# A change to a kernel

A Trainium2 kernel in raw Bass. Each change is traced through the code before it is run; then its result is given, and at the end why.

## The inputs

From the reference program:

~~~python
D_MODEL = 1024
BATCH = 1
SEQ = 256
DEPTH = 2
DEC_BATCH = 8
DEC_SEQ = 8
PAST_LEN = 1024
PAGE_SIZE = 128
HEAD_DIM = 64
ATTN_W = D_MODEL // 2
N_Q_HEADS = ATTN_W // HEAD_DIM
N_KV_HEADS = N_Q_HEADS // 4
Q_GROUP = N_Q_HEADS // N_KV_HEADS
KV_W = N_KV_HEADS * HEAD_DIM
WINDOW = 128
BLOCK = 128
ROT_DIM = HEAD_DIM // 4
ROPE_THETA = 500000.0
SSM_W = D_MODEL - ATTN_W
SSM_GROUP_CH = 16
N_SSM_GROUPS = SSM_W // SSM_GROUP_CH
SSM_STATE = 64
DT_MIN = 1e-3
DT_MAX = 1e-1
MIX_W = ATTN_W + SSM_W
IN_W = ATTN_W + 2 * KV_W + ATTN_W + 2 * SSM_W
SPLIT_IDX = (ATTN_W, ATTN_W + KV_W, ATTN_W + 2 * KV_W, 2 * ATTN_W + 2 * KV_W,
             2 * ATTN_W + 2 * KV_W + SSM_W)
EPS = 1e-6
NEG_INF = -1e30
kernel_name = "hymba_swa_sink_s5_adaln_step"
~~~

The reference program's inputs, by name, type and shape:

~~~text
x_prompt: float32 [1, 256, 1024]
x_sample: float32 [8, 8, 1024]
cache_k: float32 [2, 8, 128, 2, 64]
cache_v: float32 [2, 8, 128, 2, 64]
state_ssm_re: float32 [2, 8, 32, 64]
state_ssm_im: float32 [2, 8, 32, 64]
c_prompt: float32 [1, 1024]
c_sample: float32 [8, 1024]
norm_g: float32 [2, 1024]
w_ada: float32 [2, 1024, 3072]
b_ada: float32 [2, 3072]
w_in: float32 [2, 1024, 2304]
attn_sinks: float32 [2, 8]
ssm_a_re: float32 [2, 32, 64]
ssm_a_im: float32 [2, 32, 64]
ssm_log_dt: float32 [2, 32]
ssm_b_re: float32 [2, 32, 64, 16]
ssm_b_im: float32 [2, 32, 64, 16]
ssm_c_re: float32 [2, 32, 16, 64]
ssm_c_im: float32 [2, 32, 16, 64]
ssm_d: float32 [2, 32, 16]
w_glu: float32 [2, 512, 512]
b_glu: float32 [2, 512]
w_out: float32 [2, 1024, 1024]
final_g: float32 [1024]
~~~

## The kernel

This version passes the check below. Parts that the changes do not touch are left out, as marked.

~~~python
from contextlib import ExitStack
import numpy as np
import concourse.bass as bass
from concourse import mybir
from concourse.alu_op_type import AluOpType as ALU
F32 = mybir.dt.float32
F32R = mybir.dt.float32r
ACT = mybir.ActivationFunctionType
AX = mybir.AxisListType
P = 128
D = 1024
KT = D // P
DEPTH = 2
SEQ = 256
NB = 8
T = 8
NS = NB * T
TOK = SEQ + NS
J = TOK // T
JP = SEQ // T
HD = 64
NQ = 4
KV = 2
WIN = 128
IN_W = 2304
COL_K, COL_V, COL_ZA, COL_U, COL_ZS = 512, 640, 768, 1280, 1792
NI = 16
GC = 16
NST = 64
G = 2 * NI
MT = 4
PAST = 1024
EPS = 1e-6
NEG = -1e30
CT = 1 + NB
SCALE = HD ** -0.5
ROT = HD // 4
GELU_A = 0.044715
GELU_B = 0.7978845608028654
TWO_PI = 6.283185307179586
PI_1, PI_2 = 6.28125, 0.0019350051879882812
PI_3 = TWO_PI - PI_1 - PI_2
PI_SAFE = 3.1415925
ROUND = 12582912.0
C_ID, C_ROT, C_COS, C_SIN = 0, 128, 256, 576
C_MP, C_MS, C_SEL, C_END = 896, 1152, 1536, 1664
S_G, S_BADA, S_BGLU, S_D, S_SINKP, S_SINKS = 0, 8, 32, 36, 40, 48
S_A8R, S_A8I, S_A16R, S_A16I, S_END = 50, 66, 98, 114, 146
ROWS_L = 40
AC = 512
ADA_SS, ADA_GATE = (0, 2, 1, 3), (4, 5)
AROW = 32
UNITS = ([f"ss{m}" for m in range(16)] + [f"u{m}" for m in range(4)] + [f"q{m}" for m in range(4)]
         + ["k", "v"] + [f"za{m}" for m in range(4)] + [f"zs{m}" for m in range(4)]
         + ["glu0", "glu1"] + [f"gate{m}" for m in range(8)] + [f"out{m}" for m in range(8)])
RAW = 4
SPLIT = [u for u in UNITS if not u.startswith(("ss", "gate"))]
HL = 2
DMAS = {u: 2 if u[0] == "q" or u[:2] == "za" else 3 if u.startswith("out") else 1 for u in UNITS}
PROJ_JOBS = ([f"u{m}" for m in range(4)] + [f"q{m}" for m in range(4)] + ["k"]
             + [f"za{m}" for m in range(4)] + [f"zs{m}" for m in range(4)]
             + [f"glu{m}" for m in range(4)] + [f"out{m}" for m in range(8)])
FIRST_PROJ_JOBS = ["BT0", "BT1", "sinks"]
FIRST_JOBS = (["cT", "rowsT"] + [f"CT{n}" for n in range(4)]
              + [f"xT{k}" for k in range(KT)])
WORK_JOBS = (["rms"] + [x for c in ADA_SS for x in (f"am{c}", f"at{c}")]
             + ["WB0", "WB1", "rope0", "WB2", "WB3", "rope1", "WB4", "WB5", "rope2", "WB6", "WB7",
                "rope3", "v", "rope4", "h0", "kcT0", "kcT1"]
# ... lines 69 to 73 left out
LAST_JOBS = ["rmsF"] + [f"yT{n}" for n in range(6)]
def constants():
# ... lines 76 to 79 left out
    pos = np.concatenate([np.arange(SEQ), np.tile(PAST + np.arange(T), NB)]).astype(np.float32)
# ... lines 81 to 103 left out
    def __init__(self, banks, filled, emptied, first, layer, last):
        self.banks, self.n = banks, len(banks)
        self._filled, self._emptied = filled, emptied
        self.first, self.layer, self.last = first, layer, last
    def _at(self, l, job):
        n = self.n
        of = [sum(1 for q in range(len(x)) if q % n == b) for x in (self.first, self.layer) for b in range(n)]
        if job in self.layer:
            q = self.layer.index(job)
            return q % n, of[q % n] + l * of[n + q % n] + q // n
        if job in self.first:
            q = self.first.index(job)
            return q % n, q // n
        q = self.last.index(job)
        return q % n, of[q % n] + DEPTH * of[n + q % n] + q // n
    def bank(self, job):
        for x in (self.first, self.layer, self.last):
            if job in x:
                return self.banks[x.index(job) % self.n]
    def room(self, l, job):
        b, k = self._at(l, job)
        return self._emptied[b], k
    def ready(self, l, job):
        b, k = self._at(l, job)
        return self._filled[b], k + 1
    def taken(self, l, job):
        b, k = self._at(l, job)
        return self._emptied[b], k + 1
    def filled(self, job):
        return self._filled[self._at(0, job)[0]]
    def emptied(self, job):
        return self._emptied[self._at(0, job)[0]]
class Steps:
    def __init__(self, eng, sem):
        self.eng, self.sem, self.n = eng, sem, 0
    def add(self, ins):
        self.n += 1
        ins.then_inc(self.sem, 1)
    def wait(self):
        self.eng.wait_ge(self.sem, self.n)
    def restart(self):
        if self.n:
            self.wait()
        self.eng.sem_clear(self.sem)
        self.n = 0
def slot_of(unit):
    return UNITS.index(unit) % RAW
def loads_at(l, unit):
    s = slot_of(unit)
    own = [u for u in UNITS if slot_of(u) == s]
    return l * (16 * sum(DMAS[u] for u in own)) + 16 * sum(DMAS[u] for u in own[:own.index(unit) + 1])
def uses_at(l, unit):
    return l * (len(UNITS) // RAW) + UNITS.index(unit) // RAW + 1
def build(nc, a, out):
    ctx = ExitStack()
    with ctx:
        def sb(name, shape, dt=F32):
            return ctx.enter_context(nc.sbuf_tensor(name, shape, dt))
        def sem(name):
            return ctx.enter_context(nc.semaphore(name))
        banks = [ctx.enter_context(nc.psum_tensor(f"bank{b}", [P, 512], F32)) for b in range(8)]
        const = sb("const", [P, C_SEL])
        ident = const[:, C_ID:C_ID + P]
# ... lines 167 to 172 left out
        xT = sb("xT", [P, KT, TOK])
# ... lines 174 to 178 left out
        sq = ez
        sqsum = sb("sqsum", [P, TOK])
        rstd = sb("rstd", [P, 2, TOK])
        u_sb = sb("u_sb", [P, MT, T, J])
        U = sb("U", [P, G, J])
        HY = sb("HY", [P, 2 * NI * J])
        Hst = HY[:, :].rearrange("p (r i j) -> p r i j", r=2, i=NI)
        Ysb = HY[:, 0:G * J].rearrange("p (g j) -> p g j", g=G)
        R1 = sb("R1", [P, 4096])
# ... lines 188 to 194 left out
        xin = R2[:, 0:3 * D].rearrange("p (n d) -> p n d", n=3)
        WBt = R2[:, :].rearrange("p (i r q) -> p i r q", i=NI, r=2)
        PT = R2[:, 0:3072].rearrange("p (n v q) -> p n v q", n=3, v=KV)
# ... lines 198 to 210 left out
        Bsb = sb("Bsb", [P, DEPTH, 2, NI, GC])
# ... lines 212 to 226 left out
        small = sb("small", [P, DEPTH, S_END])
        cur = sb("cur", [P, S_END])
        hbglu = sb("hbglu", [P, MT])
        fing = sb("fing", [P, KT])
        cT = sb("cT", [P, KT, AROW])
# ... lines 232 to 238 left out
        Bbar = sb("Bbar", [P, 2, NI, GC])
        crow = R3[0:CT, 0:D]
        cexp = R3[0:CT, D:2 * D]
        rowsP = R1[0:2 * ROWS_L + KT, 0:P]
        rowsS = R1[0:3 * DEPTH * NI, P:2 * P]
        ldt = R1[0:DEPTH * NI, 2 * P:2 * P + 2]
        sel = R1[0:NQ, 330:330 + P]
        sinkc = R1[0:NQ, 320:324]
        Braw = R1[0:2 * DEPTH * NI, 512:512 + 2048]
        Craw = Gm[:, :, :, :, :].rearrange("p r i t c -> p (r i t c)")[:, 0:2048].rearrange(
            "p (n t d q) -> p n t d q", n=2 * DEPTH, t=4, d=2)
        rowsT = HY[:, 0:224]
        W = DEPTH * NI
        zz = HY[:, 256:256 + 20 * W].rearrange("p (n w) -> p n w", n=20)
        u_dram = nc.dram_tensor("u_turn", [G, GC, T, J], F32, kind="Internal").ap()
        y_dram = nc.dram_tensor("y_turn", [G, GC, T, J], F32, kind="Internal").ap()
# ... lines 255 to 257 left out
        const_in, cond_in, x_in, small_in, bc_in = (sem(n) for n in
                                                     ("const_in", "cond_in", "x_in", "small_in", "bc_in"))
# ... lines 260 to 264 left out
        proj = Ring(banks[0:3], [sem(f"proj_filled{b}") for b in range(3)],
                    [sem(f"proj_emptied{b}") for b in range(3)], FIRST_PROJ_JOBS, PROJ_JOBS, [])
        work = Ring(banks[3:8], [sem(f"work_filled{b}") for b in range(5)],
                    [sem(f"work_emptied{b}") for b in range(5)], FIRST_JOBS, WORK_JOBS, LAST_JOBS)
        dve_step, act_step, pool_step = sem("dve_step"), sem("act_step"), sem("pool_step")
        silu_c, silu_r = sem("silu_c"), sem("silu_r")
        sinks_in = sem("sinks_in")
# ... lines 272 to 276 left out
        sq_done, sq_added = sem("sq_done"), sem("sq_added")
# ... lines 278 to 294 left out
        def _(sp):
            def one_layer(l):
                return slice(l, l + 1) if isinstance(l, int) else bass.ds(l, 1)
# ... lines 298 to 328 left out
            def caches(l):
                own = one_layer(l)
                sp.dma_start(kc, a["cache_k"][own].rearrange("o b w v d -> w (o b) (v d)")).then_inc(cache_in, 16)
                for r, name in enumerate(("state_ssm_re", "state_ssm_im")):
                    src = a[name][own].rearrange("o b (i h) p -> (o b i) (h p)", h=2)
                    sp.dma_start(h0[:, r, :], src).then_inc(h0_in, 16)
                for name, dst in (("cache_k", out[6]), ("cache_v", out[7])):
                    sp.dma_start(dst[own, :, 0:WIN - T].rearrange("o b w v d -> (o b) (w v d)"),
                                 a[name][own, :, T:WIN].rearrange("o b w v d -> (o b) (w v d)")
                                 ).then_inc(cache_copied, 16)
            def skew(l):
                sp.wait_ge(zeros_set, 2)
                sp.wait_ge(*work.taken(l, "K3"))
                for s in range(T):
                    for h in range(2):
                        dst = Toep[s * GC:(s + 1) * GC, h::2, s * GC:P]
                        sp.dma_start(dst, Ksb[h * GC:(h + 1) * GC, :, 0:P - s * GC]).then_inc(skew_in, 16)
            def cached_values(l):
                sp.wait_ge(*work.ready(l, "y3"))
                sp.dma_start(vc, a["cache_v"][one_layer(l)].rearrange("o b w v d -> w (o b) (v d)"))\
                    .then_inc(vcache_in, 16)
            def first_units(l):
                for unit in UNITS[:RAW]:
                    load(l, unit)
            def rest_of_layer(l):
                for unit in UNITS[RAW:]:
                    load(l, unit)
                    if unit == "gate4":
                        cached_values(l)
                    if unit == "v":
                        caches(l)
                    if unit == "zs1":
                        skew(l)
            first_units(0)
            with sp.Fori(0, DEPTH - 1) as l:
                rest_of_layer(l)
                first_units(l + 1)
            rest_of_layer(DEPTH - 1)
            sp.wait_ge(cache_copied, DEPTH * 32)
        @block.tensor
        def _(pe):
            def mm(out_, lhsT, rhs, start, stop, free=False):
                return nc.tensor.matmul(out_, lhsT, rhs, start=start, stop=stop, skip_group_check=free)
            pe.wait_ge(const_in, 16)
            pe.wait_ge(silu_r, 1)
            b = work.bank("cT")
            for k in range(KT):
                ins = nc.tensor.transpose(b[:, k * CT:(k + 1) * CT], cexp[:, k * P:(k + 1) * P], ident[0:CT, 0:CT])
            ins.then_inc(work.filled("cT"), 1)
            b = work.bank("rowsT")
            pe.wait_ge(small_in, 16 * (7 * DEPTH + 1))
            pe.wait_ge(ldt_wide, 1)
            nc.tensor.transpose(b[:, 0:2 * ROWS_L + KT], rowsP, ident[0:2 * ROWS_L + KT, 0:2 * ROWS_L + KT])
            nc.tensor.transpose(b[:, P:P + 3 * W], rowsS, ident[0:3 * W, 0:3 * W]).then_inc(work.filled("rowsT"), 1)
            b = proj.bank("sinks")
            pe.wait_ge(sinks_in, 48)
            mm(b[:, 0:DEPTH * KV], sel, sinkc, True, True).then_inc(proj.filled("sinks"), 1)
            pe.wait_ge(bc_in, 16 * 12)
            for n in range(2):
                b = proj.bank(f"BT{n}")
                for c in range(8):
                    src = Braw[:, n * 8 + c:2048:GC]
                    ins = nc.tensor.transpose(b[:, c * 64:(c + 1) * 64], src, ident[0:64, 0:64])
                ins.then_inc(proj.filled(f"BT{n}"), 1)
            for n in range(4):
                pe.wait_ge(*work.room(0, f"CT{n}"))
                b = work.bank(f"CT{n}")
                for t in range(4):
                    ins = nc.tensor.transpose(b[:, t * P:(t + 1) * P],
                                              Craw[:, n, t].rearrange("p d q -> p (d q)"), ident)
                ins.then_inc(work.filled(f"CT{n}"), 1)
            pe.wait_ge(x_in, 32)
            for k in range(KT):
                pe.wait_ge(*work.room(0, f"xT{k}"))
                b = work.bank(f"xT{k}")
                for n, rows in enumerate((P, P, NS)):
                    ins = nc.tensor.transpose(b[:, n * P:n * P + rows], xin[0:rows, n, k * P:(k + 1) * P],
                                              ident[0:rows, 0:rows])
                ins.then_inc(work.filled(f"xT{k}"), 1)
            def sum_squares(l, job, layers):
                pe.wait_ge(*work.room(l, job))
                pe.wait_ge(sq_added, layers * KT)
                pe.wait_ge(mean_set, 3)
                mm(work.bank(job)[:, 0:TOK], mean[:, :], sqsum[:, :], True, True).then_inc(work.filled(job), 1)
            def modulation(l, kind, x):
                c = (ADA_SS if kind == "ss" else ADA_GATE)[x]
                pe.wait_ge(*work.room(l, f"am{c}"))
                b = work.bank(f"am{c}")
                for n in range(4):
# ... lines 418 to 425 left out
                pe.wait_ge(*work.taken(l, f"am{c}"))
                pe.wait_ge(*work.room(l, f"at{c}"))
                for q in range(4):
                    ins = nc.tensor.transpose(work.bank(f"at{c}")[:, q * P:(q + 1) * P], arow[:, q * P:(q + 1) * P],
                                              ident)
                    if q == 0:
                        ins.then_inc(used[s], 1)
                ins.then_inc(work.filled(f"at{c}"), 1)
            def split_passes(out_, unit, k, cols, rhs_k, first, last, moving=None):
                s = SPLIT.index(unit) % HL
                hi, lo = w_hi[:, s, cols], w_lo[:, s, cols]
                mm(out_, hi, h_hi[:, rhs_k, :], first, False)
                mm(out_, hi, h_lo[:, rhs_k, :], False, False)
                return mm(out_, lo, h_hi[:, rhs_k, :], False, last)
            def project(l, job):
                s = slot_of(job)
                pe.wait_ge(used[s], uses_at(l, job))
                pe.wait_ge(*proj.room(l, job))
                for k in range(KT):
                    ins = split_passes(proj.bank(job)[:, 0:TOK], job, k, slice(k * P, (k + 1) * P), k,
                                       k == 0, k == KT - 1)
                ins.then_inc(proj.filled(job), 1)
            def project_two(l, jobs):
                for job in jobs:
                    pe.wait_ge(used[slot_of(job)], uses_at(l, job))
                    pe.wait_ge(*proj.room(l, job))
                for k in range(KT):
                    pe.wait_ge(h_ready, l * KT + k + 1)
                    for job in jobs:
                        ins = split_passes(proj.bank(job)[:, 0:TOK], job, k, slice(k * P, (k + 1) * P), k,
                                           k == 0, k == KT - 1)
                        if k == KT - 1:
                            ins.then_inc(proj.filled(job), 1)
            def rope(l, n):
                job = f"rope{n}"
                pe.wait_ge(*work.room(l, job))
                pe.wait_ge(*proj.taken(l, f"q{n}" if n < 4 else "k"))
                mm(work.bank(job)[:, 0:TOK], rot, qraw[:, n % 2, :], True, True).then_inc(work.filled(job), 1)
            def turn_B(l, n):
                job, r, q = f"WB{n}", n % 2, n // 2
                pe.wait_ge(*work.room(l, job))
                pe.wait_ge(wb_ready, l * 8 + n + 1)
                b = work.bank(job)
                for i in range(4):
                    ins = nc.tensor.transpose(b[:, i * P:(i + 1) * P], WBq[:, n % 2, i, :], ident)
                ins.then_inc(work.filled(job), 1)
            def values(l):
                pe.wait_ge(used[slot_of("v")], uses_at(l, "v"))
                pe.wait_ge(*work.room(l, "v"))
                b, s = work.bank("v"), SPLIT.index("v") % HL
                for n, t0 in enumerate((0, P, TOK - P)):
                    for k in range(KT):
                        o, cols, toks = b[:, n * P:(n + 1) * P], slice(k * P, (k + 1) * P), slice(t0, t0 + P)
                        mm(o, h_hi[:, k, toks], w_hi[:, s, cols], k == 0, False)
                        mm(o, h_lo[:, k, toks], w_hi[:, s, cols], False, False)
                        ins = mm(o, h_hi[:, k, toks], w_lo[:, s, cols], False, k == KT - 1)
                ins.then_inc(work.filled("v"), 1)
            with pe.Fori(0, DEPTH) as l:
# ... lines 484 to 660 left out
                for m in range(8):
                    unit = f"out{m}"
                    pe.wait_ge(used[slot_of(unit)], uses_at(l, unit))
                    pe.wait_ge(*proj.room(l, unit))
                    for k in (4, 5, 6, 7, 0, 1, 2, 3):
                        if m == 0:
# ... lines 667 to 672 left out
            for n in range(6):
                job, tile, half = f"yT{n}", n // 2, n % 2
                rows = P if tile < 2 else NS
                pe.wait_ge(*work.room(DEPTH, job))
                for q in range(4):
                    ins = nc.tensor.transpose(work.bank(job)[0:rows, q * P:(q + 1) * P],
# ... lines 679 to 681 left out
        def _(act):
            step = Steps(act, act_step)
            fn = nc.scalar.activation
            act.dma_start(crow[0:1, :], a["c_prompt"]).then_inc(cond_in, 16)
            act.dma_start(crow[1:CT, :], a["c_sample"]).then_inc(cond_in, 16)
            act.dma_start(const[:, :], a["constants"][:, 0:C_SEL]).then_inc(const_in, 16)
            xv = xin
            act.dma_start(xv[:, 0:2, :], a["x_prompt"][0].rearrange("(n p) d -> p n d", p=P)).then_inc(x_in, 16)
            act.dma_start(xv[0:NS, 2, :], a["x_sample"].rearrange("b t d -> (b t) d")).then_inc(x_in, 16)
            for l in range(DEPTH):
                r0 = l * ROWS_L
                for name, at, n in (("norm_g", S_G, KT), ("b_ada", S_BADA, 3 * KT), ("b_glu", S_BGLU, MT)):
                    act.dma_start(rowsP[r0 + at:r0 + at + n, :], a[name][l].rearrange("(r p) -> r p", p=P))\
                        .then_inc(small_in, 16)
                act.dma_start(rowsP[r0 + S_D:r0 + S_D + MT, :],
                              a["ssm_d"][l].rearrange("(r g) c -> r (g c)", r=MT)).then_inc(small_in, 16)
            act.dma_start(rowsP[2 * ROWS_L:2 * ROWS_L + KT, :], a["final_g"].rearrange("(r p) -> r p", p=P))\
                .then_inc(small_in, 16)
            for l in range(DEPTH):
                for n, name in enumerate(("ssm_a_re", "ssm_a_im")):
                    r0 = n * W + l * NI
                    act.dma_start(rowsS[r0:r0 + NI, :], a[name][l].rearrange("(i h) p -> i (h p)", h=2))\
                        .then_inc(small_in, 16)
                act.dma_start(ldt[l * NI:(l + 1) * NI, :], a["ssm_log_dt"][l].rearrange("(i h) -> i h", h=2))\
                    .then_inc(small_in, 16)
            act.dma_start(small[:, :, S_SINKP:S_SINKP + 8], a["attn_sinks"].unsqueeze(0).to_broadcast([P, DEPTH, 8]))\
                .then_inc(sinks_in, 16)
            act.dma_start(sel, a["constants"][0:NQ, C_SEL:C_END]).then_inc(sinks_in, 16)
            with nc.allow_non_contiguous_dma(reason="16 numbers"):
                act.dma_start(sinkc, a["attn_sinks"].rearrange("l (v i) -> i (l v)", i=NQ)).then_inc(sinks_in, 16)
            for l in range(DEPTH):
                for r, name in enumerate(("ssm_b_re", "ssm_b_im")):
                    r0 = (2 * l + r) * NI
                    act.dma_start(Braw[r0:r0 + NI, :], a[name][l].rearrange("(i h) p c -> i (h p c)", h=2))\
                        .then_inc(bc_in, 16)
                for r, name in enumerate(("ssm_c_re", "ssm_c_im")):
                    for d in range(2):
                        act.dma_start(Craw[:, 2 * l + r, :, d, :],
                                      a[name][l].rearrange("(t g) c p -> (g c) t p", t=4)).then_inc(bc_in, 16)
            act.wait_ge(cond_in, 32)
            fn(cexp, crow, ACT.Exp, scale=-1.0).then_inc(silu_c, 1)
            act.wait_ge(ssm_exp, 1)
            fn(zz[:, 3, :], rowsT[:, P + 2 * W:P + 3 * W], ACT.Exp).then_inc(ssm_val, 1)
            act.wait_ge(ssm_exp, 2)
            fn(zz[:, 6, :], zz[:, 4, :], ACT.Exp).then_inc(ssm_val, 1)
            act.wait_ge(ssm_exp, 3)
            fn(zz[:, 7, :], zz[:, 7, :], ACT.Sin).then_inc(ssm_val, 1)
            fn(zz[:, 8, :], zz[:, 8, :], ACT.Sin).then_inc(ssm_val, 1)
            for n in range(2):
                act.wait_ge(*proj.ready(0, f"BT{n}"))
                src = proj.bank(f"BT{n}")[:, :].rearrange("p (c w) -> p w c", c=8)
                dst = Bsb[:, :, :, :, n * 8:(n + 1) * 8].rearrange("p l r i c -> p (l r i) c")
                fn(dst, src, ACT.Copy).then_inc(proj.emptied(f"BT{n}"), 1)
            for n in range(4):
                l, r = n // 2, n % 2
                act.wait_ge(*work.ready(0, f"CT{n}"))
                for h in range(2):
                    rows = slice(h * NST, (h + 1) * NST)
                    src = work.bank(f"CT{n}")[rows, :].rearrange("p (i h c) -> p i h c", h=2, c=GC)[:, :, h, :]
                    ins = fn(Csb[rows, l, r], src, ACT.Copy, scale=(-1.0 if r else 1.0))
                    if h == 1:
                        ins.then_inc(work.emptied(f"CT{n}"), 1)
                    else:
                        step.add(ins)
            step.wait()
            for k in range(KT):
                act.wait_ge(*work.taken(0, f"xT{k}"))
                if k >= 2:
                    act.wait_ge(sq_added, k - 1)
                fn(sq[:, k % 2, :], xT[:, k, :], ACT.Square).then_inc(sq_done, 1)
            def hi_part(l, n):
                unit = SPLIT[n]
                act.wait_ge(loaded[slot_of(unit)], loads_at(l, unit))
                if n >= HL:
                    old = SPLIT[n - HL]
                    if old == "v":
                        act.wait_ge(*work.ready(l, "v"))
                    elif old.startswith("glu"):
                        act.wait_ge(*proj.ready(l, f"glu{2 * int(old[3:]) + 1}"))
                    else:
                        act.wait_ge(*proj.ready(l, old))
                fn(w_hi[:, n % HL, :], raw[:, slot_of(unit), :], ACT.Copy).then_inc(hi_done, 1)
            def root(l, job):
                act.wait_ge(*work.ready(l, job))
                fn(rstd[:, 1, :], work.bank(job)[:, 0:TOK], ACT.Identity, bias=epsb[:, 0:1])\
                    .then_inc(work.emptied(job), 1)
                act.wait_ge(*work.taken(l, job))
                step.add(fn(rstd[:, 0, :], rstd[:, 1, :], ACT.Ln))
                step.wait()
                fn(rstd[:, 0, :], rstd[:, 0, :], ACT.Exp, scale=-0.5).then_inc(rstd_raw, 1)
            act.wait_ge(mean_set, 3)
            def modulation_rows(l, c):
                act.wait_ge(*work.ready(l, f"am{c}"))
                order = ADA_SS + ADA_GATE
                if c != order[0]:
                    act.wait_ge(*work.ready(l, f"at{order[order.index(c) - 1]}"))
                fn(arow, work.bank(f"am{c}")[:, :], ACT.Copy).then_inc(work.emptied(f"am{c}"), 1)
            with act.Fori(0, DEPTH) as l:
                step.restart()
# ... lines 781 to 806 left out
                def raw_rows(n, job):
                    act.wait_ge(*proj.ready(l, job))
                    if n >= 2:
                        act.wait_ge(*work.taken(l, f"rope{n - 2}"))
                    fn(qraw[:, n % 2, :], proj.bank(job)[:, 0:TOK], ACT.Copy).then_inc(proj.emptied(job), 1)
                def turned_B(n):
                    act.wait_ge(*work.ready(l, f"WB{n}"))
                    src = work.bank(f"WB{n}")[:, :].rearrange("p (i q) -> p i q", i=4)
                    fn(WBt[:, 4 * (n // 2):4 * (n // 2) + 4, n % 2, :], src, ACT.Copy)\
                        .then_inc(work.emptied(f"WB{n}"), 1)
# ... lines 817 to 864 left out
                def gate(n, job):
                    act.wait_ge(*proj.ready(l, job))
                    if n >= 2:
                        before = f"za{n - 2}" if n - 2 < 4 else f"zs{n - 6}"
                        act.wait_ge(*proj.taken(l, before))
                    fn(ez[:, n % 2, :], proj.bank(job)[:, 0:TOK], ACT.Tanh, scale=0.5).then_inc(gate_tanh, 1)
# ... lines 871 to 921 left out
                def exponentials(g):
                    buf, n = ((P0, NQ), (P1, NQ), (Ps, 2))[g]
                    act.wait_ge(max_ready, l * 3 + g + 1)
                    for v in range(KV):
                        for i in range(n):
                            x = v * n + i
                            fn(buf[:, v, i, :], buf[:, v, i, :], ACT.Exp, scale=SCALE, bias=sm[:, g, 1, x:x + 1],
                               accum_out=sm[:, g, 2, x:x + 1])
                    fn(sm[:, g, 3, 0:KV * n], sm[:, g, 3, 0:KV * n], ACT.Exp).then_inc(p_exp, 1)
# ... lines 931 to 959 left out
                for m in range(8):
                    act.wait_ge(x_ready, l * KT + m + 1)
                    if m >= 2:
                        act.wait_ge(sq_added, (l + 1) * KT + m - 1)
                    fn(sq[:, m % 2, :], xT[:, m, :], ACT.Square).then_inc(sq_done, 1)
                    if m < 6:
                        hi_part(l, 22 + m)
# ... lines 967 to 978 left out
            act.dma_start(out[0][0].rearrange("(n p) d -> p n d", p=P), ybuf[:, 0:2, :]).then_inc(y_stored, 16)
            act.dma_start(out[1].rearrange("b t d -> (b t) d"), ybuf[0:NS, 2, :]).then_inc(y_stored, 16)
            act.wait_ge(y_stored, 32)
        @block.vector
        def _(dve):
# ... lines 984 to 986 left out
            def own(ins):
                step.add(ins)
                step.wait()
            v.memset(mean[:, :], 1.0 / D).then_inc(mean_set, 1)
            v.memset(epsb[:, :], EPS).then_inc(mean_set, 1)
            v.memset(cT[:, :, CT:], 0.0).then_inc(mean_set, 1)
            step.add(v.memset(Apow[:, :, 0, :, 0:1], 1.0))
            step.add(v.memset(Apow[:, :, 1, :, 0:1], 0.0))
            dve.wait_ge(silu_c, 1)
            own(ts(cexp, cexp, 1.0, None, ALU.add))
            own(v.reciprocal(cexp, cexp))
            tt(cexp, crow, cexp, ALU.mult).then_inc(silu_r, 1)
            dve.wait_ge(small_in, 16 * (7 * DEPTH + 1))
            cp(rowsS[2 * W:3 * W, :].rearrange("p (h q) -> p h q", h=2),
               ldt.unsqueeze(2).to_broadcast([W, 2, NST])).then_inc(ldt_wide, 1)
            dve.wait_ge(*work.ready(0, "cT"))
            cp(cT[:, :, 0:CT], work.bank("cT")[:, 0:KT * CT].rearrange("p (k c) -> p k c", c=CT))\
                .then_inc(work.emptied("cT"), 1)
            dve.wait_ge(*work.ready(0, "rowsT"))
            step.add(cp(rowsT[:, 0:2 * ROWS_L + KT], work.bank("rowsT")[:, 0:2 * ROWS_L + KT]))
            cp(rowsT[:, P:P + 3 * W], work.bank("rowsT")[:, P:P + 3 * W]).then_inc(work.emptied("rowsT"), 1)
            step.wait()
            dve.wait_ge(*work.taken(0, "rowsT"))
            step.add(cp(small[:, :, 0:ROWS_L], rowsT[:, 0:2 * ROWS_L].rearrange("p (l r) -> p l r", l=DEPTH)))
            step.add(cp(fing[:, :], rowsT[:, 2 * ROWS_L:2 * ROWS_L + KT]))
            dve.wait_ge(*proj.ready(0, "sinks"))
            cp(small[:, :, S_SINKS:S_SINKS + KV],
               proj.bank("sinks")[:, 0:DEPTH * KV].rearrange("p (l s) -> p l s", l=DEPTH))\
                .then_inc(proj.emptied("sinks"), 1)
            a_re, a_im = rowsT[:, P:P + W], rowsT[:, P + W:P + 2 * W]
            dt_, ard, th, mag, rs, rc = (zz[:, n, :] for n in (3, 4, 5, 6, 7, 8))
            k1, k2, t1, t2, den, nr = (zz[:, n, :] for n in (9, 10, 11, 12, 13, 14))
            dve.wait_ge(*work.taken(0, "rowsT"))
            step.wait()
            cp(zz[:, 0, :], a_re).then_inc(ssm_exp, 1)
            dve.wait_ge(ssm_val, 1)
            own(tt(th, a_im, dt_, ALU.mult))
# ... lines 1024 to 1034 left out
            own(ts(rc, rc, TWO_PI / 4, PI_SAFE, ALU.add, ALU.min))
            ts(rc, rc, -PI_SAFE, None, ALU.max).then_inc(ssm_exp, 1)
            own(tt(t1, a_re, a_re, ALU.mult))
            own(tt(t2, a_im, a_im, ALU.mult))
# ... lines 1039 to 1041 left out
            def power(r, n0, n1):
                return Apow[:, :, r, :, n0:n1]
            def flat(x):
                return x.rearrange("p (l i) -> p l i", l=DEPTH).unsqueeze(3)
# ... lines 1046 to 1077 left out
            step.add(ts(sv[:, :, S_A16I + NI:S_A16I + 2 * NI], q[0], 2.0, None, ALU.mult))
            step.wait()
            cp(zz[:, 0, 0:1], zz[:, 0, 1:2]).then_inc(ssm_ready, 1)
            def add_square(n, done):
                dve.wait_ge(sq_done, done)
                if n:
                    dve.wait_ge(sq_added, done - 1)
                    tt(sqsum[:, :], sqsum[:, :], sq[:, n % 2, :], ALU.add).then_inc(sq_added, 1)
                else:
                    cp(sqsum[:, :], sq[:, 0, :]).then_inc(sq_added, 1)
            for k in range(KT):
                dve.wait_ge(*work.ready(0, f"xT{k}"))
                cp(xT[:, k, :], work.bank(f"xT{k}")[:, 0:TOK]).then_inc(work.emptied(f"xT{k}"), 1)
                if k:
                    add_square(k - 1, k)
            add_square(KT - 1, KT)
            def newton(n):
                dve.wait_ge(rstd_raw, n)
                own(tt(sqsum[:, :], rstd[:, 0, :], rstd[:, 0, :], ALU.mult))
                own(tt(sqsum[:, :], sqsum[:, :], rstd[:, 1, :], ALU.mult))
                own(ts(sqsum[:, :], sqsum[:, :], -0.5, 1.5, ALU.mult, ALU.add))
                own(tt(rstd[:, 0, :], rstd[:, 0, :], sqsum[:, :], ALU.mult))
            def lo_part(l, n):
                unit = SPLIT[n]
                dve.wait_ge(hi_done, l * len(SPLIT) + n + 1)
                tt(w_lo[:, n % HL, :], raw[:, slot_of(unit), :], w_hi[:, n % HL, :].bitcast(F32), ALU.subtract)\
                    .then_inc(used[slot_of(unit)], 1)
            def samples(ap):
                return ap[..., SEQ:TOK].rearrange("p (b t) -> p b t", b=NB)
            def per_sample(m):
                return mod[:, m, 1:CT].unsqueeze(2).to_broadcast([P, NB, T])
            def modulation_of(l, x):
                c = (ADA_SS + ADA_GATE)[x]
                dst = mod[:, 4 * c:4 * c + 4, :]
                dve.wait_ge(*work.ready(l, f"at{c}"))
                src = work.bank(f"at{c}")[:, :].rearrange("p (q j c) -> p q c j", j=4, c=AROW)[:, :, 0:CT, :]
                v.tensor_reduce(dst, src, AX.X, ALU.add).then_inc(work.emptied(f"at{c}"), 1)
                dve.wait_ge(*work.taken(l, f"at{c}"))
                bias = cur[:, S_BADA + 4 * c:S_BADA + 4 * c + 4].unsqueeze(2).to_broadcast([P, 4, CT])
                if c in (2, 3):
                    own(tt(dst, dst, bias, ALU.add))
                    g = cur[:, S_G + 4 * (c - 2):S_G + 4 * (c - 1)].unsqueeze(2).to_broadcast([P, 4, CT])
                    stt(dst, dst, 1.0, g, ALU.add, ALU.mult).then_inc(mod_ready, 1)
                else:
                    tt(dst, dst, bias, ALU.add).then_inc(mod_ready, 1)
            with dve.Fori(0, DEPTH) as l:
                step.restart()
                own(cp(cur[:, :], small[:, bass.ds(l, 1), :].rearrange("p o s -> p (o s)")))
                step.add(ts(hbglu[:, :], cur[:, S_BGLU:S_BGLU + MT], 0.5, None, ALU.mult))
                newton(l + 1)
                step.wait()
                for k in range(KT):
                    tt(xn[:, k, :], xT[:, k, :], rstd[:, 0, :], ALU.mult).then_inc(norm_done, 1)
                modulation_of(l, 0)
                modulation_of(l, 1)
# ... lines 1133 to 1180 left out
                def wide_of(s0, n, shape):
                    re = cur[:, s0:s0 + NI].unsqueeze(1).unsqueeze(3).to_broadcast(shape)
                    im = cur[:, s0 + NI:s0 + 3 * NI].rearrange("p (r i) -> p r i", r=2).unsqueeze(3)\
                        .to_broadcast(shape)
                    return re, im
# ... lines 1186 to 1192 left out
                def silu(n, job, dst):
                    dve.wait_ge(gate_tanh, l * 8 + n + 1)
                    stt(dst, ez[:, n % 2, :], 1.0, proj.bank(job)[:, 0:TOK], ALU.add, ALU.mult).then_inc(proj.emptied(job), 1)
# ... lines 1196 to 1199 left out
                for k in range(1, JP // 2):
                    H = Hst[:, :, :, 2 * k]
# ... lines 1202 to 1257 left out
                def normalize(g):
                    buf, n = ((P0, NQ), (P1, NQ), (Ps, 2))[g]
                    x = KV * n
                    dve.wait_ge(p_exp, l * 3 + g + 1)
                    own(tt(sm[:, g, 2, 0:x], sm[:, g, 2, 0:x], sm[:, g, 3, 0:x], ALU.add))
                    own(v.reciprocal(sm[:, g, 4, 0:x], sm[:, g, 2, 0:x]))
                    r = sm[:, g, 4, 0:x].rearrange("p (v i) -> p v i", v=KV).unsqueeze(3)\
                        .to_broadcast([P, KV, n, buf.shape[3]])
                    tt(buf, buf, r, ALU.mult).then_inc(p_ready, 1)
# ... lines 1267 to 1344 left out
        def _(pool):
            step = Steps(pool, pool_step)
            tt = nc.gpsimd.tensor_tensor
            def own(ins):
                step.add(ins)
                step.wait()
# ... lines 1351 to 1356 left out
            def prepare(l, before):
                one = bass.ds(l, 1)
                def flat(ap):
                    return ap.rearrange("p o i x -> p (o i) x")
# ... lines 1361 to 1368 left out
                def turned(n):
# ... lines 1370 to 1376 left out
                    for q in range(2):
                        A = Apow[:, one, q, i0:i0 + 4, T - 1::-1].rearrange("p o i s -> p (o i) s").unsqueeze(3)\
                            .to_broadcast(shape)
                        B = Bbar[:, q if r == 0 else 1 - q, i0:i0 + 4, :].unsqueeze(2).to_broadcast(shape)
# ... lines 1381 to 1392 left out
                for i0 in range(0, NI, 2):
# ... lines 1394 to 1396 left out
                    for r in range(2):
                        for q in range(2):
                            A = Apow[:, one, q, i0:i0 + 2, :].rearrange("p o i s -> p (o i) s").unsqueeze(3)\
                                .to_broadcast(shape)
                            C = Csb[:, one, q if r == 0 else 1 - q, i0:i0 + 2, :].rearrange("p o i c -> p (o i) c")\
# ... lines 1402 to 1416 left out
NAMES = ["x_prompt", "x_sample", "cache_k", "cache_v", "state_ssm_re", "state_ssm_im", "c_prompt", "c_sample",
         "norm_g", "w_ada", "b_ada", "w_in", "attn_sinks", "ssm_a_re", "ssm_a_im", "ssm_log_dt",
         "ssm_b_re", "ssm_b_im", "ssm_c_re", "ssm_c_im", "ssm_d", "w_glu", "b_glu", "w_out", "final_g"]
OUTS = [(1, SEQ, D), (NB, T, D), (DEPTH, 1, WIN, KV, HD), (DEPTH, 1, WIN, KV, HD), (DEPTH, 1, G, NST),
        (DEPTH, 1, G, NST), (DEPTH, NB, WIN, KV, HD), (DEPTH, NB, WIN, KV, HD), (DEPTH, NB, G, NST),
        (DEPTH, NB, G, NST)]
def kernel(**inputs):
    import concourse.bacc as bacc
    from concourse.bass_utils import run_bass_kernel_spmd
    nc = bacc.Bacc("TRN2", target_bir_lowering=False, num_devices=1, dynamic_dma_scratch_size=1024)
    arrays = {f"in_{n}": np.ascontiguousarray(inputs[n]) for n in NAMES}
    arrays["in_constants"] = constants()
    a = {n[3:]: nc.dram_tensor(n, x.shape, mybir.dt.from_np(x.dtype), kind="ExternalInput").ap()
         for n, x in arrays.items()}
    out = [nc.dram_tensor(f"out_{i}", s, F32, kind="ExternalOutput").ap() for i, s in enumerate(OUTS)]
    build(nc, a, out)
    r = run_bass_kernel_spmd(nc, [arrays], core_ids=[0])
    return tuple(r.results[0][f"out_{i}"] for i in range(len(OUTS)))
~~~

## The check

Each version is built for the chip and then run in the instruction-level simulator with its race detector on. The run must end, and the outputs must be finite and agree with the reference within bounds. A version can fail by a data race, a semaphore race, a deadlock, NaN or inf, wrong values, a read of memory that it has not written, or a refusal by the build. The simulator fills memory that was never written with NaN and refuses most reads of bytes that still belong to an earlier tile.

## Change 1, to the kernel above

~~~diff
--- before.py
+++ after.py
@@ -46,7 +46,8 @@
 C_MP, C_MS, C_SEL, C_END = 896, 1152, 1536, 1664
 S_G, S_BADA, S_BGLU, S_D, S_SINKP, S_SINKS = 0, 8, 32, 36, 40, 48
 S_A8R, S_A8I, S_A16R, S_A16I, S_END = 50, 66, 98, 114, 146
-ROWS_L = 40
+R_G, R_BADA, R_BGLU, R_D, R_FIN, R_END = (0, DEPTH * KT, 4 * DEPTH * KT, 4 * DEPTH * KT + DEPTH * MT,
+                                          4 * DEPTH * KT + 2 * DEPTH * MT, 4 * DEPTH * KT + 2 * DEPTH * MT + KT)
 AC = 512
 ADA_SS, ADA_GATE = (0, 2, 1, 3), (4, 5)
 AROW = 32
@@ -61,8 +62,7 @@
              + [f"za{m}" for m in range(4)] + [f"zs{m}" for m in range(4)]
              + [f"glu{m}" for m in range(4)] + [f"out{m}" for m in range(8)])
 FIRST_PROJ_JOBS = ["BT0", "BT1", "sinks"]
-FIRST_JOBS = (["cT", "rowsT"] + [f"CT{n}" for n in range(4)]
-              + [f"xT{k}" for k in range(KT)])
+FIRST_JOBS = (["cT", "rowsT"] + [f"xT{k}" for k in range(KT)] + [f"CT{n}" for n in range(4)])
 WORK_JOBS = (["rms"] + [x for c in ADA_SS for x in (f"am{c}", f"at{c}")]
              + ["WB0", "WB1", "rope0", "WB2", "WB3", "rope1", "WB4", "WB5", "rope2", "WB6", "WB7",
                 "rope3", "v", "rope4", "h0", "kcT0", "kcT1"]
@@ -239,7 +239,7 @@
         Bbar = sb("Bbar", [P, 2, NI, GC])
         crow = R3[0:CT, 0:D]
         cexp = R3[0:CT, D:2 * D]
-        rowsP = R1[0:2 * ROWS_L + KT, 0:P]
+        rowsP = R1[0:R_END, 0:P]
         rowsS = R1[0:3 * DEPTH * NI, P:2 * P]
         ldt = R1[0:DEPTH * NI, 2 * P:2 * P + 2]
         sel = R1[0:NQ, 330:330 + P]
@@ -359,7 +359,31 @@
                         caches(l)
                     if unit == "zs1":
                         skew(l)
+            sp.dma_start(crow[0:1, :], a["c_prompt"]).then_inc(cond_in, 16)
+            sp.dma_start(crow[1:CT, :], a["c_sample"]).then_inc(cond_in, 16)
+            for name, r0, r1 in (("norm_g", R_G, R_BADA), ("b_ada", R_BADA, R_BGLU), ("b_glu", R_BGLU, R_D)):
+                sp.dma_start(rowsP[r0:r1, :], a[name].rearrange("l (r p) -> (l r) p", p=P)).then_inc(small_in, 16)
+            sp.dma_start(rowsP[R_D:R_FIN, :], a["ssm_d"].rearrange("l (r g) c -> (l r) (g c)", r=MT))\
+                .then_inc(small_in, 16)
+            sp.dma_start(rowsP[R_FIN:R_END, :], a["final_g"].rearrange("(r p) -> r p", p=P)).then_inc(small_in, 16)
+            for n, name in enumerate(("ssm_a_re", "ssm_a_im")):
+                sp.dma_start(rowsS[n * W:(n + 1) * W, :], a[name].rearrange("l (i h) p -> (l i) (h p)", h=2))\
+                    .then_inc(small_in, 16)
+            sp.dma_start(ldt, a["ssm_log_dt"].rearrange("l (i h) -> (l i) h", h=2)).then_inc(small_in, 16)
             first_units(0)
+            for r, name in enumerate(("ssm_b_re", "ssm_b_im")):
+                sp.dma_start(Braw[r * W:(r + 1) * W, :], a[name].rearrange("l (i h) p c -> (l i) (h p c)", h=2))\
+                    .then_inc(bc_in, 16)
+            for r, name in enumerate(("ssm_c_re", "ssm_c_im")):
+                for l in range(DEPTH):
+                    for d in range(2):
+                        sp.dma_start(Craw[:, 2 * l + r, :, d, :],
+                                     a[name][l].rearrange("(t g) c p -> (g c) t p", t=4)).then_inc(bc_in, 16)
+            sp.dma_start(small[:, :, S_SINKP:S_SINKP + 8], a["attn_sinks"].unsqueeze(0).to_broadcast([P, DEPTH, 8]))\
+                .then_inc(sinks_in, 16)
+            sp.dma_start(sel, a["constants"][0:NQ, C_SEL:C_END]).then_inc(sinks_in, 16)
+            with nc.allow_non_contiguous_dma(reason="16 numbers"):
+                sp.dma_start(sinkc, a["attn_sinks"].rearrange("l (v i) -> i (l v)", i=NQ)).then_inc(sinks_in, 16)
             with sp.Fori(0, DEPTH - 1) as l:
                 rest_of_layer(l)
                 first_units(l + 1)
@@ -376,14 +400,22 @@
                 ins = nc.tensor.transpose(b[:, k * CT:(k + 1) * CT], cexp[:, k * P:(k + 1) * P], ident[0:CT, 0:CT])
             ins.then_inc(work.filled("cT"), 1)
             b = work.bank("rowsT")
-            pe.wait_ge(small_in, 16 * (7 * DEPTH + 1))
+            pe.wait_ge(small_in, 16 * 8)
             pe.wait_ge(ldt_wide, 1)
-            nc.tensor.transpose(b[:, 0:2 * ROWS_L + KT], rowsP, ident[0:2 * ROWS_L + KT, 0:2 * ROWS_L + KT])
+            nc.tensor.transpose(b[:, 0:R_END], rowsP, ident[0:R_END, 0:R_END])
             nc.tensor.transpose(b[:, P:P + 3 * W], rowsS, ident[0:3 * W, 0:3 * W]).then_inc(work.filled("rowsT"), 1)
+            pe.wait_ge(x_in, 32)
+            for k in range(KT):
+                pe.wait_ge(*work.room(0, f"xT{k}"))
+                b = work.bank(f"xT{k}")
+                for n, rows in enumerate((P, P, NS)):
+                    ins = nc.tensor.transpose(b[:, n * P:n * P + rows], xin[0:rows, n, k * P:(k + 1) * P],
+                                              ident[0:rows, 0:rows])
+                ins.then_inc(work.filled(f"xT{k}"), 1)
             b = proj.bank("sinks")
             pe.wait_ge(sinks_in, 48)
             mm(b[:, 0:DEPTH * KV], sel, sinkc, True, True).then_inc(proj.filled("sinks"), 1)
-            pe.wait_ge(bc_in, 16 * 12)
+            pe.wait_ge(bc_in, 16 * 10)
             for n in range(2):
                 b = proj.bank(f"BT{n}")
                 for c in range(8):
@@ -397,14 +429,6 @@
                     ins = nc.tensor.transpose(b[:, t * P:(t + 1) * P],
                                               Craw[:, n, t].rearrange("p d q -> p (d q)"), ident)
                 ins.then_inc(work.filled(f"CT{n}"), 1)
-            pe.wait_ge(x_in, 32)
-            for k in range(KT):
-                pe.wait_ge(*work.room(0, f"xT{k}"))
-                b = work.bank(f"xT{k}")
-                for n, rows in enumerate((P, P, NS)):
-                    ins = nc.tensor.transpose(b[:, n * P:n * P + rows], xin[0:rows, n, k * P:(k + 1) * P],
-                                              ident[0:rows, 0:rows])
-                ins.then_inc(work.filled(f"xT{k}"), 1)
             def sum_squares(l, job, layers):
                 pe.wait_ge(*work.room(l, job))
                 pe.wait_ge(sq_added, layers * KT)
@@ -682,44 +706,16 @@
         def _(act):
             step = Steps(act, act_step)
             fn = nc.scalar.activation
-            act.dma_start(crow[0:1, :], a["c_prompt"]).then_inc(cond_in, 16)
-            act.dma_start(crow[1:CT, :], a["c_sample"]).then_inc(cond_in, 16)
             act.dma_start(const[:, :], a["constants"][:, 0:C_SEL]).then_inc(const_in, 16)
-            xv = xin
-            act.dma_start(xv[:, 0:2, :], a["x_prompt"][0].rearrange("(n p) d -> p n d", p=P)).then_inc(x_in, 16)
-            act.dma_start(xv[0:NS, 2, :], a["x_sample"].rearrange("b t d -> (b t) d")).then_inc(x_in, 16)
-            for l in range(DEPTH):
-                r0 = l * ROWS_L
-                for name, at, n in (("norm_g", S_G, KT), ("b_ada", S_BADA, 3 * KT), ("b_glu", S_BGLU, MT)):
-                    act.dma_start(rowsP[r0 + at:r0 + at + n, :], a[name][l].rearrange("(r p) -> r p", p=P))\
-                        .then_inc(small_in, 16)
-                act.dma_start(rowsP[r0 + S_D:r0 + S_D + MT, :],
-                              a["ssm_d"][l].rearrange("(r g) c -> r (g c)", r=MT)).then_inc(small_in, 16)
-            act.dma_start(rowsP[2 * ROWS_L:2 * ROWS_L + KT, :], a["final_g"].rearrange("(r p) -> r p", p=P))\
-                .then_inc(small_in, 16)
-            for l in range(DEPTH):
-                for n, name in enumerate(("ssm_a_re", "ssm_a_im")):
-                    r0 = n * W + l * NI
-                    act.dma_start(rowsS[r0:r0 + NI, :], a[name][l].rearrange("(i h) p -> i (h p)", h=2))\
-                        .then_inc(small_in, 16)
-                act.dma_start(ldt[l * NI:(l + 1) * NI, :], a["ssm_log_dt"][l].rearrange("(i h) -> i h", h=2))\
-                    .then_inc(small_in, 16)
-            act.dma_start(small[:, :, S_SINKP:S_SINKP + 8], a["attn_sinks"].unsqueeze(0).to_broadcast([P, DEPTH, 8]))\
-                .then_inc(sinks_in, 16)
-            act.dma_start(sel, a["constants"][0:NQ, C_SEL:C_END]).then_inc(sinks_in, 16)
-            with nc.allow_non_contiguous_dma(reason="16 numbers"):
-                act.dma_start(sinkc, a["attn_sinks"].rearrange("l (v i) -> i (l v)", i=NQ)).then_inc(sinks_in, 16)
-            for l in range(DEPTH):
-                for r, name in enumerate(("ssm_b_re", "ssm_b_im")):
-                    r0 = (2 * l + r) * NI
-                    act.dma_start(Braw[r0:r0 + NI, :], a[name][l].rearrange("(i h) p c -> i (h p c)", h=2))\
-                        .then_inc(bc_in, 16)
-                for r, name in enumerate(("ssm_c_re", "ssm_c_im")):
-                    for d in range(2):
-                        act.dma_start(Craw[:, 2 * l + r, :, d, :],
-                                      a[name][l].rearrange("(t g) c p -> (g c) t p", t=4)).then_inc(bc_in, 16)
+            act.dma_start(xin[:, 0:2, :], a["x_prompt"][0].rearrange("(n p) d -> p n d", p=P)).then_inc(x_in, 16)
+            act.dma_start(xin[0:NS, 2, :], a["x_sample"].rearrange("b t d -> (b t) d")).then_inc(x_in, 16)
             act.wait_ge(cond_in, 32)
-            fn(cexp, crow, ACT.Exp, scale=-1.0).then_inc(silu_c, 1)
+            fn(cexp, crow, ACT.Tanh, scale=0.5).then_inc(silu_c, 1)
+            for k in range(KT):
+                act.wait_ge(*work.taken(0, f"xT{k}"))
+                if k >= 2:
+                    act.wait_ge(sq_added, k - 1)
+                fn(sq[:, k % 2, :], xT[:, k, :], ACT.Square).then_inc(sq_done, 1)
             act.wait_ge(ssm_exp, 1)
             fn(zz[:, 3, :], rowsT[:, P + 2 * W:P + 3 * W], ACT.Exp).then_inc(ssm_val, 1)
             act.wait_ge(ssm_exp, 2)
@@ -730,8 +726,13 @@
             for n in range(2):
                 act.wait_ge(*proj.ready(0, f"BT{n}"))
                 src = proj.bank(f"BT{n}")[:, :].rearrange("p (c w) -> p w c", c=8)
-                dst = Bsb[:, :, :, :, n * 8:(n + 1) * 8].rearrange("p l r i c -> p (l r i) c")
-                fn(dst, src, ACT.Copy).then_inc(proj.emptied(f"BT{n}"), 1)
+                for r in range(2):
+                    dst = Bsb[:, :, r, :, n * 8:(n + 1) * 8]
+                    ins = fn(dst, src[:, r * W:(r + 1) * W, :].rearrange("p (l i) c -> p l i c", l=DEPTH), ACT.Copy)
+                    if r == 1:
+                        ins.then_inc(proj.emptied(f"BT{n}"), 1)
+                    else:
+                        step.add(ins)
             for n in range(4):
                 l, r = n // 2, n % 2
                 act.wait_ge(*work.ready(0, f"CT{n}"))
@@ -744,11 +745,6 @@
                     else:
                         step.add(ins)
             step.wait()
-            for k in range(KT):
-                act.wait_ge(*work.taken(0, f"xT{k}"))
-                if k >= 2:
-                    act.wait_ge(sq_added, k - 1)
-                fn(sq[:, k % 2, :], xT[:, k, :], ACT.Square).then_inc(sq_done, 1)
             def hi_part(l, n):
                 unit = SPLIT[n]
                 act.wait_ge(loaded[slot_of(unit)], loads_at(l, unit))
@@ -993,26 +989,34 @@
             step.add(v.memset(Apow[:, :, 0, :, 0:1], 1.0))
             step.add(v.memset(Apow[:, :, 1, :, 0:1], 0.0))
             dve.wait_ge(silu_c, 1)
-            own(ts(cexp, cexp, 1.0, None, ALU.add))
-            own(v.reciprocal(cexp, cexp))
-            tt(cexp, crow, cexp, ALU.mult).then_inc(silu_r, 1)
-            dve.wait_ge(small_in, 16 * (7 * DEPTH + 1))
+            stt(cexp, cexp, 1.0, crow, ALU.add, ALU.mult).then_inc(silu_r, 1)
+            dve.wait_ge(small_in, 16 * 8)
             cp(rowsS[2 * W:3 * W, :].rearrange("p (h q) -> p h q", h=2),
                ldt.unsqueeze(2).to_broadcast([W, 2, NST])).then_inc(ldt_wide, 1)
             dve.wait_ge(*work.ready(0, "cT"))
-            cp(cT[:, :, 0:CT], work.bank("cT")[:, 0:KT * CT].rearrange("p (k c) -> p k c", c=CT))\
+            ts(cT[:, :, 0:CT], work.bank("cT")[:, 0:KT * CT].rearrange("p (k c) -> p k c", c=CT), 0.5, None, ALU.mult)\
                 .then_inc(work.emptied("cT"), 1)
             dve.wait_ge(*work.ready(0, "rowsT"))
-            step.add(cp(rowsT[:, 0:2 * ROWS_L + KT], work.bank("rowsT")[:, 0:2 * ROWS_L + KT]))
+            step.add(cp(rowsT[:, 0:R_END], work.bank("rowsT")[:, 0:R_END]))
             cp(rowsT[:, P:P + 3 * W], work.bank("rowsT")[:, P:P + 3 * W]).then_inc(work.emptied("rowsT"), 1)
             step.wait()
             dve.wait_ge(*work.taken(0, "rowsT"))
-            step.add(cp(small[:, :, 0:ROWS_L], rowsT[:, 0:2 * ROWS_L].rearrange("p (l r) -> p l r", l=DEPTH)))
-            step.add(cp(fing[:, :], rowsT[:, 2 * ROWS_L:2 * ROWS_L + KT]))
-            dve.wait_ge(*proj.ready(0, "sinks"))
-            cp(small[:, :, S_SINKS:S_SINKS + KV],
-               proj.bank("sinks")[:, 0:DEPTH * KV].rearrange("p (l s) -> p l s", l=DEPTH))\
-                .then_inc(proj.emptied("sinks"), 1)
+            for s0, n, r0 in ((S_G, KT, R_G), (S_BADA, 3 * KT, R_BADA), (S_BGLU, MT, R_BGLU), (S_D, MT, R_D)):
+                step.add(cp(small[:, :, s0:s0 + n], rowsT[:, r0:r0 + DEPTH * n].rearrange("p (l r) -> p l r", l=DEPTH)))
+            step.add(cp(fing[:, :], rowsT[:, R_FIN:R_END]))
+            def add_square(n, done):
+                dve.wait_ge(sq_done, done)
+                if n:
+                    dve.wait_ge(sq_added, done - 1)
+                    tt(sqsum[:, :], sqsum[:, :], sq[:, n % 2, :], ALU.add).then_inc(sq_added, 1)
+                else:
+                    cp(sqsum[:, :], sq[:, 0, :]).then_inc(sq_added, 1)
+            for k in range(KT):
+                dve.wait_ge(*work.ready(0, f"xT{k}"))
+                cp(xT[:, k, :], work.bank(f"xT{k}")[:, 0:TOK]).then_inc(work.emptied(f"xT{k}"), 1)
+                if k:
+                    add_square(k - 1, k)
+            add_square(KT - 1, KT)
             a_re, a_im = rowsT[:, P:P + W], rowsT[:, P + W:P + 2 * W]
             dt_, ard, th, mag, rs, rc = (zz[:, n, :] for n in (3, 4, 5, 6, 7, 8))
             k1, k2, t1, t2, den, nr = (zz[:, n, :] for n in (9, 10, 11, 12, 13, 14))
@@ -1078,19 +1082,11 @@
             step.add(ts(sv[:, :, S_A16I + NI:S_A16I + 2 * NI], q[0], 2.0, None, ALU.mult))
             step.wait()
             cp(zz[:, 0, 0:1], zz[:, 0, 1:2]).then_inc(ssm_ready, 1)
-            def add_square(n, done):
-                dve.wait_ge(sq_done, done)
-                if n:
-                    dve.wait_ge(sq_added, done - 1)
-                    tt(sqsum[:, :], sqsum[:, :], sq[:, n % 2, :], ALU.add).then_inc(sq_added, 1)
-                else:
-                    cp(sqsum[:, :], sq[:, 0, :]).then_inc(sq_added, 1)
-            for k in range(KT):
-                dve.wait_ge(*work.ready(0, f"xT{k}"))
-                cp(xT[:, k, :], work.bank(f"xT{k}")[:, 0:TOK]).then_inc(work.emptied(f"xT{k}"), 1)
-                if k:
-                    add_square(k - 1, k)
-            add_square(KT - 1, KT)
+            dve.wait_ge(*proj.ready(0, "sinks"))
+            cp(small[:, :, S_SINKS:S_SINKS + KV],
+               proj.bank("sinks")[:, 0:DEPTH * KV].rearrange("p (l s) -> p l s", l=DEPTH))\
+                .then_inc(proj.emptied("sinks"), 1)
+            dve.wait_ge(*proj.taken(0, "sinks"))
             def newton(n):
                 dve.wait_ge(rstd_raw, n)
                 own(tt(sqsum[:, :], rstd[:, 0, :], rstd[:, 0, :], ALU.mult))
@@ -1120,6 +1116,7 @@
                     stt(dst, dst, 1.0, g, ALU.add, ALU.mult).then_inc(mod_ready, 1)
                 else:
                     tt(dst, dst, bias, ALU.add).then_inc(mod_ready, 1)
+            dve.wait_ge(sinks_in, 48)
             with dve.Fori(0, DEPTH) as l:
                 step.restart()
                 own(cp(cur[:, :], small[:, bass.ds(l, 1), :].rearrange("p o s -> p (o s)")))
~~~

### Trace

1. Hunks in order.
 - Constants: `ROWS_L` becomes `R_G..R_END`.
 - `FIRST_JOBS`: the xT jobs move ahead of the CT jobs (work ring, banks 3 to 7).
 - `rowsP` becomes `R1[0:R_END, 0:P]`.
 - SP: takes the cond, small, bc and sinks loads; `Braw` rows are reordered.
 - PE: waits 16*8 and 16*10; the xT transposes move before sinks, BT and CT.
 - ACT: most DMAs leave; Exp becomes Tanh; the squares move up; the `Bsb` copy is split by r.
 - DVE: silu becomes one `stt`; 0.5 goes into the `cT` copy; four `small` copies; xT and the squares move before the SSM arithmetic; the sinks copy moves after it; new waits on `taken sinks` and `sinks_in`.

2. Row numbers, with DEPTH=2, KT=8, MT=4: R_G=0, R_BADA=16, R_BGLU=64, R_D=72, R_FIN=80, R_END=88.
 - The old height was 2*40+8=88, so the transpose still fills columns 0:88 and `rowsS` still starts at column 128.
 - norm_g gives 2*8=16 rows, b_ada 48, b_glu 8, ssm_d 8 (g=8 by c=16 makes 128 columns), final_g 8. Every row is written.
 - `small[:, :, s0:s0 + n]` takes `rowsT[:, r0:r0 + DEPTH * n]` split `(l r)`, the order the DMAs wrote. S_G, S_BADA, S_BGLU and S_D cover columns 0:40, as before.

3. DMA counts. `small_in`: 5 row loads, 2 for a_re and a_im, 1 for ldt, so 8*16; PE and DVE both wait `16 * 8`. `bc_in`: 2 for b, 2*2*2=8 for c, so 10*16; PE waits `16 * 10`. `sinks_in` keeps 3, or 48. `cond_in` has 32 and ACT waits 32. All waits are for full totals, which the Trainium skill (DMA page) requires before data counts as landed.

4. Does the new `Braw` row order reach the right place in `Bsb`? Row = r*32 + l*16 + i. PE transposes 64 rows into columns c*64 + w, and ACT views them as `p w c`. For r=1 it takes w 32:64, splits `(l i)`, and writes `Bsb[:, :, 1, :, n*8:(n+1)*8]`. Element w=32+16+3 lands at l=1, r=1, i=3. The operand has three free dims on each side. Correct.

5. Who covers the r=0 copy's read of the proj bank and its write of `Bsb`? It increments `act_step`; r=1 increments `emptied`. The later `step.wait()` covers 2+4=6 increments before any `root`. For another engine waiting only on `emptied`, the r=0 copy is the earlier instruction in ACT's queue, which the Trainium skill (PSUM page) calls strict FIFO for ScalarE. The two copies write disjoint r planes.

6. Work ring by hand: cT bank slot 0, rowsT 1, xT0 2, xT1 3, xT2 4, xT3 0, xT4 1, xT5 2, xT6 3, xT7 4, CT0 0, CT1 1, CT2 2, CT3 3. Per-slot totals are 3,3,3,3,2, as any order of 14 jobs gives, so the layer offsets do not change.
 - xT0 room is emptied[2]>=0. xT3 room is emptied[0]>=1, met by the DVE `cT` read. xT7 room is emptied[4]>=1, from xT2.
 - CT0 room is emptied[0]>=2, from cT and xT3. CT3 room is emptied[3]>=2, from xT1 and xT6.
 - `rms` at l=0 needs emptied[0]>=3, that is, CT0 copied.

7. Can a mixed-engine `emptied` count be met early? ACT's `taken(0,"xT3")` is emptied[0]>=2. ACT's own CT0 increment would be the third, and it needs CT0 filled, which PE issues only after room >=2. No other increment can stand in for xT3's. The repeated DVE wait `taken(0,"rowsT")` is emptied[1]>=1, already met by then. It closes.

8. Is there a cycle?
 - PE: cT, rowsT, xT0..7, sinks, BT, CT.
 - DVE: silu, ldt_wide, cT, rowsT, xT with squares, SSM, sinks.
 - ACT: Tanh, squares, SSM functions, BT, CT.
 - rowsT needs `ldt_wide`, which DVE issues before it waits for cT. xT3 needs cT emptied, which DVE issues before waiting for xT.
 - ACT reaches `ssm_exp` only after square 7, which needs DVE's xT7 copy and sq_added>=6. DVE issues both before the SSM part.
 - BT and sinks have no room wait. SP issues the bc and sinks loads after `first_units(0)`. `load` is left out; at l=0 these are the first uses of four slots, and that call already stood first on SP. No cycle appears.

9. Squares: for k=0, ACT waits taken xT0; DVE copies xT1, then `add_square(0, 1)` waits sq_done>=1. In the middle, k=4: ACT waits sq_added>=3, so adds 0..2 are done and `sq[:, 0, :]` (last read by add 2) is free. Last: `add_square(7, 8)` waits sq_done>=8 and sq_added>=7. PE's rms waits sq_added>=8. Counts hold.

10. Does the SSM arithmetic now overwrite live `sqsum` or `xT`? Both are their own `sb` tensors. The printed SSM scratch is `zz`, in HY columns 256:896, apart from `rowsT`. `ez`'s definition and lines 1046 to 1077 are left out; by then DVE has seen sq_done reach 8 and consumed every square.

11. Silu: tanh(c/2) in `cexp`, then (`cexp`+1)*`crow` in place, and 0.5 on the way from PSUM. c*sigmoid(c)=0.5*c*(1+tanh(c/2)), so the result agrees. The `stt` inputs both start at partition 0, so the mixed-quadrant hazard of the Trainium skill (Vector engine page) does not arise. `crow` is covered by cond_in through `silu_c`. The removed `own` calls also waited for the Apow memsets; the step wait after the `rowsT` copies now covers those.

12. `small`: columns 40:48 come by DMA, 48:50 from the sinks copy, 50:146 from the SSM part. Before `cp(cur[:, :], small[...])` stand `step.wait()`, `taken(0,"sinks")` = emptied[2]>=1, and `wait_ge(sinks_in, 48)`. All writers are ordered. In R1, `sel` 330:458, `sinkc` 320:324, `ldt` 256:258 and `Braw` 512:2560 are disjoint.

13. Lost ordering: squares used to follow the BT and CT copies on ACT, so `sq_done` implied finished `Csb` and `Bsb`. Could a reader have leaned on it? Pool's waits in `prepare` are partly left out. The old `ssm_ready` did not imply the copies either, since DVE raised it without waiting for BT or CT, so a Pool wait on that alone would not have covered them. Layer work through `rms` still follows on PE and ACT, after CT in both queues. No fault appears in print.

14. Weighing: counts, ring positions, layouts and arithmetic agree. The riskiest new access is the `cur` copy reading the DMA-written `small` columns, closed by `dve.wait_ge(sinks_in, 48)`. The residual risk is Pool's unseen waits before `Bsb`, `Csb` and the `Gm` bytes under `Craw`. The forecast is a pass.

Verdict before the run: it passes the check (chance of passing: 84 in 100).

### Result

The version passed the check.

## Why change 1 passed

A near version failed with a data race:

~~~text
RaceCondition: Single-core race (core 0)
READ(small) without proper synchronization with prior op WRITE(small) which is DVE instruction #92, but this READ is only synchronized with DVE instructions through #90.
Prior Instruction I-2982 : DVE TensorCopy wait:S[proj_filled2]>=1 out=[dt.float32@small_set+48:[[292, 128], [146, 2], [1, 2]]] in=[dt.float32@bank2_set:[[512, 128], [1, 4]]]  update:S[proj_emptied2]++1
Current Instruction I-2990 : DVE TensorCopy out=[dt.float32@cur_set:[[146, 128], [1, 146]]] in=[dt.float32@small_set:R[DVE_tmp_2995][[292, 128], [1, 146]]]  update:S[dve_step]++1
~~~

From that version to this one:

~~~diff
--- before.py
+++ after.py
@@ -1087,4 +1087,5 @@
                proj.bank("sinks")[:, 0:DEPTH * KV].rearrange("p (l s) -> p l s", l=DEPTH))\
                 .then_inc(proj.emptied("sinks"), 1)
+            dve.wait_ge(*proj.taken(0, "sinks"))
             def newton(n):
                 dve.wait_ge(rstd_raw, n)
@@ -1116,4 +1117,5 @@
                 else:
                     tt(dst, dst, bias, ALU.add).then_inc(mod_ready, 1)
+            dve.wait_ge(sinks_in, 48)
             with dve.Fori(0, DEPTH) as l:
                 step.restart()
~~~

The weakest place is the first read of `small` in the layer loop, `own(cp(cur[:, :], small[:, bass.ds(l, 1), :]...))`, which reads all 146 columns. The change moved the sinks copy, which writes columns 48:50, from early in the DVE program to just before that loop, and raises only `emptied("sinks")`, not `dve_step`. So the step waits do not cover it.

`dve.wait_ge(*proj.taken(0, "sinks"))`, emptied[2]>=1, makes DVE wait for that copy's completion. The near version lacked it: its message names the write `small_set+48`, updating `proj_emptied2`, as instruction #92, and the `cur` read as synchronized only through #90.

In the old kernel the same copy stood before `dve.wait_ge(ssm_val, 1)` and many `own` waits. A wait on a later DVE instruction's increment orders it by the queue, which the PSUM page calls strict FIFO for VectorE.

The deciding rule behind the message: a same-engine read after write on VectorE needs a wait or an explicit drain; the Vector engine page says that the automatic DRAIN does not make it safe.

`dve.wait_ge(sinks_in, 48)` orders the DMA into columns 40:48 directly on DVE. Otherwise the link runs through PE's `sinks_in` wait and `ready(0, "sinks")`. Whether the version fails without this line alone is not run.

On a chip. No chip run of this version is shown, and a pass in the simulator leaves that open.

The trace in hindsight. The forecast was right. Step 12 decided it, naming both waits before the `cur` copy; step 14 cited only `sinks_in`, while the near version's message concerns the `taken` wait.

Step 7 is right in "emptied[1]>=1, already met by then": only the first wait is in the diff as context, but the repeat still stands in the kernel, after a wait for the same count. 

Steps 8, 10 and 13 rested partly on left-out lines (`load`, `ez`, `prepare`). The pass settles for the simulator the doubt over Pool's waits before `Bsb`, `Csb` and `Gm`, and the absence of a cycle.

To carry over. When a copy moves later on the same engine, check that its own semaphore, or that of a later compute instruction on that queue, is waited on by that engine, or that an explicit drain of it stands, before its first read of the copy's output.
